# A change to a kernel

A Trainium2 kernel in raw Bass. Each change is traced through the code before it is run; then its result is given, and at the end why.

## The inputs

From the reference program:

~~~python
D_MODEL = 1024
BATCH = 1
SEQ = 128
DEPTH = 2
DEC_BATCH = 1
DEC_SEQ = 512
PAST_LEN = 128
GRID_W = 64
N_BRANCH = 4
BRANCH_W = 256
CONV_W = 3
GQA_HEADS = 4
GQA_KV_HEADS = 2
GQA_GROUP = GQA_HEADS // GQA_KV_HEADS
GQA_HEAD_DIM = 64
RET_HEADS = 4
RET_KEY_DIM = 64
RET_VAL_DIM = 64
RET_CHUNK = 128
DIFF_HEADS = 4
DIFF_HEAD_DIM = 32
Q_BLOCK = 128
ROPE_THETA = 10000.0
EPS = 1e-6
GQA_Q_W = GQA_HEADS * GQA_HEAD_DIM
GQA_KV_W = GQA_KV_HEADS * GQA_HEAD_DIM
RET_QK_W = RET_HEADS * RET_KEY_DIM
RET_V_W = RET_HEADS * RET_VAL_DIM
DIFF_QK_W = DIFF_HEADS * 2 * DIFF_HEAD_DIM
DIFF_V_W = DIFF_HEADS * 2 * DIFF_HEAD_DIM
IN_WIDTHS = (
    BRANCH_W, BRANCH_W, BRANCH_W, BRANCH_W,
    GQA_Q_W, GQA_KV_W, GQA_KV_W, BRANCH_W,
    RET_QK_W, RET_QK_W, RET_V_W, BRANCH_W,
    DIFF_QK_W, DIFF_QK_W, DIFF_V_W, BRANCH_W,
)
IN_W = sum(IN_WIDTHS)
kernel_name = "hybrid_prefix_diffusion_step"
~~~

The reference program's inputs, by name, type and shape:

~~~text
x_prompt: float32 [1, 128, 1024]
x_sample: float32 [1, 512, 1024]
cache_gqa_k: float32 [1, 2, 128, 2, 64]
cache_gqa_v: float32 [1, 2, 128, 2, 64]
cache_diff_k: float32 [1, 2, 128, 4, 2, 32]
cache_diff_v: float32 [1, 2, 128, 4, 64]
state_ret: float32 [1, 2, 2, 4, 64, 64]
c: float32 [1, 1024]
c_ctx: float32 [1024]
w_ada: float32 [2, 1024, 3072]
b_ada: float32 [2, 3072]
norm_gain: float32 [2, 1024]
w_in: float32 [2, 1024, 3840]
conv_w: float32 [2, 3, 256]
gqa_q_gain: float32 [2, 64]
gqa_k_gain: float32 [2, 64]
ret_decay: float32 [2, 2, 4]
diff_lambda: float32 [2, 4, 32]
diff_norm_gain: float32 [2, 64]
w_branch: float32 [2, 4, 256, 1024]
w_mgate: float32 [2, 1024, 4096]
w_out: float32 [2, 1024, 1024]
final_gain: float32 [1024]
~~~

## The kernel

This version passes the check below. Parts that the changes do not touch are left out, as marked.

~~~python
import math
from contextlib import ExitStack
import concourse.bass as bass
import concourse.mybir as mybir
from concourse.alu_op_type import AluOpType as ALU
ACT = mybir.ActivationFunctionType
AX = mybir.AxisListType
F32 = mybir.dt.float32
F32R = mybir.dt.float32r
P = 128
DM = 1024
KT = DM // P
DEPTH = 2
NT = 5
TOK = NT * P
HALF = TOK // 2
GRID_W = 64
RAW = 2
EARLY = 6
EARLY_SLOTS = [2, 3, 4, 5, 1]
CW = 256
WARM_ADA, WARM_TURN = 1, 2
WK = KT + 2
EPS = 1e-6
KEYS = 5 * P
CTX_KEYS = 5
O_SCALE = 2.0 ** -30
LAMBDA_INIT = [0.8 - 0.6 * math.exp(-0.3 * l) for l in range(DEPTH)]
A_BG, A_CG, A_IN, A_GATE = 0, 256, 512, 768
B_Q, B_KV, B_GATE = 1024, 1280, 1536
C_Q, C_K, C_V, C_GATE = 1792, 2048, 2304, 2560
D_Q, D_K, D_V, D_GATE = 2816, 3072, 3328, 3584
R_GAIN, R_BADA, R_CONV, R_CTX, R_C, R_END = 0, 16, 64, 76, 84, 92
C_ID, C_ONE, C_RF, C_GF, C_RB, C_GB, C_POS, C_HALF, C_END = 0, 128, 256, 384, 512, 640, 768, 772, 780
ROPE_B, ROPE_D = 4 * 2 * 64, 4 * 2 * 32
class Step:
    def __init__(self, kind, l=0, br="", t=0, h=0, n=0, kt=0, what="", part=0, comps=(), src="", col=0, branch=None,
                 c=0, blk=0, half=0, j=0, pi=0, dest="", b=0, k=0, q=0, of=None):
        self.of = of
        self.kind, self.l, self.br, self.t, self.h, self.n, self.kt = kind, l, br, t, h, n, kt
        self.what, self.part, self.comps, self.src, self.col, self.branch = what, part, comps, src, col, branch
        self.c, self.blk, self.half, self.j, self.pi, self.dest, self.b, self.k, self.q = c, blk, half, j, pi, dest, b, k, q
def spread(main, side):
    out, at = [], 0
    for i, m in enumerate(main):
        out += m
        upto = (i + 1) * len(side) // len(main)
        for s in side[at:upto]:
            out += s
        at = upto
    return out
def staged(rows):
    n = max(g for g, _, _ in rows) + 1
    out = [[] for _ in range(n)]
    for g, _, steps in sorted(rows, key=lambda r: (r[0], r[1])):
        out[g] += steps
    return out
def key_groups(l, br):
    rows = []
    for i, kt in enumerate([0, CTX_KEYS, 1, 2, 3, 4]):
        rows.append((i, 5, [Step("cat", l=l, br=br, what="k", kt=kt)]))
        rows.append((i + 1, 0, [Step("turn", l=l, br=br, what="k", kt=kt)]))
    return staged(rows)
def query_groups(l, br):
# ... lines 65 to 67 left out
    for t in range(NT):
        for h in range(4):
# ... lines 70 to 84 left out
            rows.append((e + 1, 10, [Step("comb", l=l, br=br, t=t, h=h)]))
            e += 2 if br == "B" or t == 0 else 3
            rows.append((e, 2, [Step("pt", l=l, br=br, t=t, h=h)]))
            if h == 3 and (br == "B" or t == 0):
                rows.append((e + 1, 1, [Step("pv", l=l, br=br, t=t, h=h, comps=[0, 1])]))
            elif h % 2 and br == "D" and t > 0:
# ... lines 91 to 93 left out
                rows.append((e + 3, 11, [Step("onorm", l=l, br=br, t=t, part=0)]))
                rows.append((e + 5, 11, [Step("onorm", l=l, br=br, t=t, part=1)]))
                rows.append((e + 7, 3, [Step("yturn", l=l, br=br, t=t)]))
    return staged(rows)
def retention_groups(l):
    rows = []
    for t in range(NT):
        rows.append((2 * t, 5, [Step("kdecay", l=l, t=t)]))
        rows.append((2 * t + 2, 0, [Step("delta", l=l, t=t)]))
    for i in range(3):
        rows.append((2 * NT + 2 + i, 9 * (i > 0), [Step("scan", l=l, part=i)]))
    g = 2 * NT
    for t in range(NT):
        rows.append((g, 6, [Step("qdecay", l=l, t=t)]))
        rows.append((g + 2, 3, [Step("rturn", l=l, t=t)]))
        rows.append((g + 4, 2, [Step("rscore", l=l, t=t)]))
        rows.append((g + 6, 1, [Step("rout", l=l, t=t)]))
        rows.append((g + 9, 0, [Step("oturn", l=l, br="C", t=t)]))
        rows.append((g + 9, 7, [Step("onorm", l=l, br="C", t=t, part=0)]))
        rows.append((g + 10, 8, [Step("onorm", l=l, br="C", t=t, part=1)]))
        rows.append((g + 12, 4, [Step("yturn", l=l, br="C", t=t)]))
        g += 4
    return staged(rows)
def make_plan():
    plan = []
    n_chunk = [0]
    def chunk(l, src, col, branch=None):
        c = Step("load", l=l, n=n_chunk[0], src=src, col=col, branch=branch)
        n_chunk[0] += 1
        return c
    def pieces(c):
        return [Step("split", l=c.l, n=c.n, part=i, of=c) for i in range(4 if c.branch is None else 5)]
    order = [0, 4, 1, 5, 2, 6, 3, 7]
    early = [Step("asplit", l=0, c=c, q=1) for c in order]
    later = [(l, g, kh) for l, g in ((0, 4), (0, 5), (1, 0), (1, 1), (1, 2), (1, 3), (1, 4), (1, 5)) for kh in range(2)]
    for l in range(DEPTH):
        phases = []
        def ysplits(br):
            return [Step("ysplit", l=l, br=br, half=h) for h in range(2)]
        def tok(src, col, dest):
            c = chunk(l, src, col)
            return c, [[Step("ztok", l=l, n=c.n, t=t, dest=dest)] for t in range(NT)]
        def wide(src, ca, cb, lone):
            if src == "w_out" and n_chunk[0] % 2:
                ca, cb = cb, ca
            (a, name_a), (b, name_b) = ca, cb
            a, b = chunk(l, src, a), chunk(l, src, b)
            kind = "out" if src == "w_out" else "ztok"
            names = [name_a, name_b] if a.n % 2 == 0 else [name_b, name_a]
            one = lambda c, name: [Step(kind, l=l, n=c.n, t=lone, dest=name, q=c.col // CW if kind == "out" else 0)]
            two = [[Step(kind, l=l, n=a.n, j=b.n, pi=1, t=t, dest=name_a, what=names, q=min(a.col, b.col) // CW if kind == "out" else 0)]
                   for t in range(NT) if t != lone]
            out = []
            for k, u in enumerate([one(a, name_a)] + two + [one(b, name_b)]):
                c = {0: a, NT: b}.get(k)
                out += [[("chunk", c, 1, 0.5)] * (c is not None) + [Step("pass", l=l, n=u[0].n, q=0, of=u[0])], [Step("pass", l=l, n=u[0].n, q=1, of=u[0])], u]
            return out
        def feat(col, dest):
            c = chunk(l, "w_in", col)
            return c, [[Step("zfeat", l=l, n=c.n, blk=b, half=h, dest=dest)] for b in range(2) for h in range(2)]
        def gates(i, pi, q):
            c = chunk(l, "w_mgate", i * DM + q * CW, branch=i)
            return c, [[Step("gate", l=l, n=c.n, blk=b, half=h),
                        Step("branch", l=l, n=c.n, blk=b, half=h, j=2 * q + b, pi=pi)]
                       for b in range(2) for h in range(2)]
        p1 = wide("w_in", (D_K, "dk"), (D_Q, "dq"), 0) if l else [tok("w_in", D_K, "dk"), tok("w_in", D_Q, "dq")]
        pa = [feat(A_CG, "cg"), feat(A_IN, "in")]
        p2 = [tok("w_in", D_V, "dv"), feat(D_GATE, "gate"), feat(A_GATE, "agate"), feat(A_BG, "bg")]
        p3 = [gates(0, 0, q) for q in range(4)]
        p4 = wide("w_in", (B_KV, "bkv"), (B_Q, "bq"), 4)
        p4b = [feat(B_GATE, "gate")]
        p5 = [gates(3, 1, q) for q in range(4)]
        p6 = wide("w_in", (C_K, "ck"), (C_Q, "cq"), 0)
        p6b = [tok("w_in", C_V, "cv"), feat(C_GATE, "gate")]
        p7 = [gates(1, 2, q) for q in range(4)]
        p8 = [gates(2, 3, q) for q in range(4)]
        p9 = wide("w_out", (0, ""), (CW, ""), 0) + wide("w_out", (2 * CW, ""), (3 * CW, ""), 4)
        def units(ch):
            out = []
            for c, us in ch:
                for k, u in enumerate(us):
                    out += [[("chunk", c, 2, 1)] * (k == 0) + [Step("pass", l=l, n=c.n, q=0, of=u[0])], [Step("pass", l=l, n=c.n, q=1, of=u[0])], u]
            return out
        def pair(two):
            (ck, _), (cq, _) = two
            k, q = units(two[:1]), units(two[1:])
            k[0][0], q[0] = ("chunk", ck, 1, 1), q[0][1:]
            q[9] = [("chunk", cq, 1, 1)] + q[9]
            kt, qt = ([sum(x[3 * t:3 * t + 3], []) for t in range(NT)] for x in (k, q))
            out = [kt[0]]
            for t in range(NT - 1):
                out += [kt[t + 1], qt[t]]
            return out + [qt[NT - 1]]
        body = []
        flat = lambda groups: [s for g in groups for s in g]
        if l == 0:
            def quarter(j):
                return [Step("adat", l=0, c=order[2 * j + 1]), *[Step("warm", part=WARM_TURN - (j < 3))] * (j > 1), Step("scales", l=0, part=j), Step("hquarter", l=0, part=j)]
            for i, c in enumerate(order):
                body += [early[i]]
                body += [Step("hstat", l=0, t=i - 1)] * (i in (1, 2)) + [Step("xscale", l=0, t=i - 2)] * (i in (2, 3))
                body += [Step("hturn", l=0, t=0)] * (i == 3)
                if i % 2:
                    body += [Step("adat", l=0, c=order[i - 1])]
                elif i:
                    body += quarter(i // 2 - 1)
                body += [Step("hearly", l=0, t=1)] * (i == 4)
                body += [Step("ada", l=0, c=c, of=early[i])] + [Step("warm", part=WARM_ADA)] * (i in (5, 6))
            first = pieces(p1[0][0])
            for piece in first:
                piece.k = 1
            body += [p1[0][0]] + [Step("xfirst", l=0, t=2)] + first[:2] + quarter(3) + first[2:]
            second = Step("hturn", l=0, t=1, part=1)
            body += [Step("lowpart", of=piece) for piece in first[:2]] + [second] + [Step("lowpart", of=piece) for piece in first[2:]]
            body += [Step("hround", l=0, t=1, of=second), Step("hstat", l=0, t=2), Step("xscale", l=0, t=2)]
        if l == 0:
            for i, unit in enumerate(pair(p1)):
                body += unit + [Step("xfirst", l=0, t=t) for t in (3, 4)] * (i == 0)
                if i in (1, 3, 5):
                    t = 2 + i // 2
                    body += [Step("hturn", l=l, t=t)] + [Step("hstat", l=l, t=t + 1), Step("xscale", l=l, t=t + 1)] * (t + 1 < NT)
        else:
            plan[plan.index("next")] = ("chunk", p1[0][0][1], 0, 0, "now")
            p1[0] = p1[0][1:]
            for i in range(NT + 1):
                body += flat(p1[3 * i:3 * i + 3])
                if i < 3:
                    body += [Step("xscale", l=l, t=4)] * (i == 1) + [Step("hturn", l=l, t=2 + i)]
        body += [Step("decays", part=0)] * (l == 0)
        u = units(pa)
        for t in range(1, NT):
            u[2 * t - 1] = u[2 * t - 1] + [Step("vec", l=l, br="D", t=t, part=1)]
        if l == 0:
            u[4] = u[4] + [Step("decays", part=1)]
            for i in range(4 * DEPTH):
                u[8 + 2 * i] = u[8 + 2 * i] + [Step("mask", l=i // 4, h=i % 4)]
        body += flat(u[:3]) + spread(u[3:], key_groups(l, "D"))
        m = units(p2) + units(p3)
        bg = 15 + 2 * 12
        for i in range(6):
            m[1 + 2 * i] = m[1 + 2 * i] + [Step("conv", l=l, b=i // 3, part=i % 3)]
        for b in range(2):
            m[bg + 2 + 2 * b] = m[bg + 2 + 2 * b] + [Step("conv", l=l, b=b, part=3)]
        m[bg + 11] = m[bg + 11] + [Step("convend", l=l, b=b, half=h) for h in range(2) for b in range(2)] + ysplits("A")
        body += spread(m, query_groups(l, "D"))
        p4[0] = p4[0] + ysplits("D")
        for t in range(NT + 1):
            body += flat(p4[3 * t:3 * t + 3])
            body += [Step("vec", l=l, br="B", t=i, part=p) for i, p in (((t - 2, 1), (t - 1, 0)) if t < NT - 1 else ((2, 1), (3, 0)) if t == NT else ()) if i >= 0]
        m = units(p4b) + units(p5)
        m[0] = [("chunk", p4b[0][0], 1, 1)] + m[0][1:]
        for i, t, part in ((0, NT - 2, 1), (1, NT - 1, 0), (5, NT - 1, 1)):
            m[i] = m[i] + [Step("vec", l=l, br="B", t=t, part=part)]
        body += flat(m[:12]) + spread(m[12:], key_groups(l, "B") + query_groups(l, "B"))
        u = p6 + units(p6b)
        u[0] = u[0] + ysplits("B")
        body += flat(u[:33])
        body += spread(u[33:] + units(p7), retention_groups(l))
        u = units(p8)
        u[0] = ysplits("C") + [Step("gate_out", l=l)] + u[0]
        for t in range(NT):
            u[2 + 7 * t] = u[2 + 7 * t] + [Step("xload", l=l, t=t)]
        for c in range(2):
            u[36 + 4 * c] = u[36 + 4 * c] + [Step("gate_in", l=l, c=c)]
        for t in range(2):
            u[45 + t] = u[45 + t] + [Step("msplit", l=l, t=t)]
        body += flat(u)
        u = p9
        outs = [u[3 * i + 2][0] for i in range(2 * NT + 2)]
        for i, s in enumerate(outs):
            at = 3 * (i + (i <= NT + 1)) + 2
            u[at] = u[at] + [Step("square", l=l, t=s.t, q=s.q, of=s)]
        for t in (2, 3, 4):
            u[3 * (t - 2) + 2] = u[3 * (t - 2) + 2] + [Step("msplit", l=l, t=t)]
        if l + 1 < DEPTH:
            ahead, u[33] = u[33][0], u[33][1:]
            u[32] = [u[32][0], ("chunk", ahead[1], 0, 0, "now")] + u[32][1:]
            early = Step("hturn", l=1, t=1, part=1)
            u[35] = [u[35][0], Step("hround", l=1, t=1, of=early), "next"] + u[35][1:]
        u, last = flat(u[:21]), u[21:]
        body += u
        for t in range(NT):
            turned = l + 1 < DEPTH and t >= 2
            body += [Step("xscale", l=l + 1, t=0)] * (turned and t == 2)
            body += flat(last[3 * t:3 * t + 3])
            body += [Step("xscale", l=l + 1, t=t - 1)] * turned + [Step("hturn", l=l + 1, t=0)] * (turned and t == 2) + [early] * (turned and t == 3)
            if l + 1 < DEPTH:
                body += [Step("scales", l=l + 1)] * (t == 0) + [Step("hstat", l=l + 1, t=t)]
                body += [Step("xout", l=l, t=t)]
            else:
                body += [Step("ynorm", l=l, t=t - 1, part=0)] * (t > 0)
                body += [Step("ynorm", l=l, t=t - 1, part=1)] * (0 < t < NT - 1) + [Step("ystat", l=l, t=t)]
                body += [Step("ynorm", l=l, t=i, part=p) for i, p in ((t - 1, 1), (t, 0), (t, 1))] * (t == NT - 1)
        plan += body
    chunks = [e[1] for e in plan if isinstance(e, tuple)]
    nxt = {c.n: d for c, d in zip(chunks, chunks[1:])}
    out, due, passes = [], [], 0
    for e in plan:
        if isinstance(e, tuple):
            _, c, delay, gap, *now = e
            host = (c.src == "w_in" and c.col in (B_GATE, C_V, C_GATE)) or c.branch in (1, 2) or \
                (c.src == "w_out" and c.col == CW)
            if later and host:
                l, a, kh = later.pop(0)
                load = Step("asplit", l=l, c=a, half=kh)
                due.append((passes + delay + 1, load))
                due += [(passes + 7 + 1 * i, Step("adav", l=l, c=a, half=kh, part=i, of=load)) for i in range(4)]
                due += [(passes + 13 + i, Step("adas", l=l, c=a, half=i)) for i in range(2 * kh)]
            if c.n in nxt:
                if now:
                    group = pieces(nxt[c.n])
                    for piece in group:
                        piece.k = 1
                    out += [nxt[c.n]] + group + [Step("lowpart", of=piece) for piece in group]
                    continue
                due.append((passes + delay, nxt[c.n]))
                for i, piece in enumerate(pieces(nxt[c.n])):
                    piece.k = 1
                    at = passes + delay + int(gap * i)
                    due += [(at, piece), (at + 1 * (delay > 1), Step("lowpart", of=piece))]
            continue
        out.append(e)
        if e.kind == "pass":
            passes += 1
            out += [s for at, s in due if at == passes]
            due = [(at, s) for at, s in due if at > passes]
    assert not later and not due
    return number(out)
def number(plan):
    n = dict.fromkeys(("big", "big_act", "out", "bk", "tg", "tp", "hturn", "to", "sc", "maps", "exps", "rscore",
                       "adat", "adav", "adas", "pieces", "raw", "pow", "es", "head", "comb", "cat", "hstat", "ysplit", "msplit", "mod",
                       "square", "qturn", "kdecay", "qdecay", "ada", "asplit", "vec", "bkd"), 0)
    raw_total = [0] * EARLY
    chunk_used, first_piece = {}, {}
    pieces_of, es_turn, head_to, qslot_sc, last_big = {}, {}, {}, {}, {}
    raws, comb_of, v_tiles, z_tiles = {}, {}, {}, {}
    for s in plan:
        k = s.kind
        s.before = dict(n)
        if k in ("load", "asplit"):
            s.slot = EARLY_SLOTS[n["asplit"] % 5] if s.q == 1 else n["raw"] % RAW
            s.last = raws.get(s.slot)
            raws[s.slot] = s
            raw_total[s.slot] += 0 if k == "load" and s.n == 0 else 32 if k == "load" and s.branch is not None else 16
            s.raw_target = raw_total[s.slot]
            n["raw"] += s.q != 1
            if k == "asplit":
                s.a = n["asplit"]
                n["asplit"] += 1
        if k == "split":
            s.rows = (2 * s.part, 2 * s.part + 2)
            s.used = chunk_used.get(s.n - 2)
            n["pieces"] += 1
            s.of.last_piece = s.piece = n["pieces"]
            if s.part == 0:
                first_piece[s.n] = n["pieces"] - 1
            pieces_of[s.n] = n["pieces"]
        if k == "adav":
            n["adav"] += 2
            s.of.last_use = n["adav"]
        if k == "adas":
            n["adas"] += 1
            s.sc_exp, s.sc_sm = n["exps"], n["rscore"]
        if k == "ada":
            s.a = n["ada"]
            n["ada"] += 1
            assert s.of.a == s.a
        if k in ("ztok", "zfeat", "gate", "out"):
            s.big = n["big"]
            s.bank = s.big % 2
            s.pieces = pieces_of[s.n]
            new = s.j if s.pi and k in ("ztok", "out") else s.n
            s.pieces = pieces_of[new]
            s.first = s.n not in chunk_used
            s.piece0 = first_piece[new] if new not in chunk_used else None
            s.bank_free = last_big.get(s.bank)
            n["big"] += 1
            chunk_used[s.n] = (n["big"], chunk_used.get(s.n, (0, 0))[1])
            if s.pi and k in ("ztok", "out"):
                chunk_used[s.j] = (n["big"], 0)
            if k == "out":
                n["out"] += 1
                last_big[s.bank] = ("out", n["out"])
            else:
                n["big_act"] += 1
                for dest in s.what if k == "ztok" and s.pi else [s.dest]:
                    if k == "ztok" and dest in ("dk", "dq", "bkv", "bq"):
                        z_tiles[(s.l, "D" if dest[0] == "d" else "B", s.t)] = n["big_act"]
                if k == "ztok" and s.dest in ("dv", "bkv"):
                    v_tiles[(s.l, "D" if s.dest == "dv" else "B", s.t)] = n["big_act"]
                last_big[s.bank] = ("act", n["big_act"])
        if k in ("branch", "ada"):
            s.bk_evac, s.bk_tg = n["bkd"], n["mod"]
            if k == "branch":
                s.bk = n["bk"]
                s.pieces = pieces_of[s.n]
                n["bk"] += 1
                chunk_used[s.n] = (chunk_used[s.n][0], n["bk"])
            if k == "branch" and s.pi == 0:
                n["mod"] = n["tg"]
            else:
                n["bkd"] += 1
        if k == "gate" or (k == "zfeat" and s.dest in ("gate", "agate")):
            s.tg = n["tg"]
            n["tg"] += 1
        if k == "branch":
            s.tg = n["tg"] - 1
            if s.pi == 0:
                n["mod"] = n["tg"]
        if k in ("turn", "pt", "hturn", "rturn") and not (k == "turn" and s.br == "B" and s.what == "q"):
            s.tp = n["tp"]
            s.tp_h = n["hturn"]
            n["tp"] += 1
        if k == "hturn":
            s.of = s
            n["hturn"] += 1
        if k in ("pv", "oturn", "yturn", "delta", "rout", "adat") or (k == "turn" and s.br == "B" and s.what == "q"):
            s.to = n["to"]
            n["to"] += 1
        if k in ("map", "rscore"):
            s.sc = n["sc"]
            s.sc_exp, s.sc_sm = n["exps"], n["rscore"]
            n["sc"] += 1
            if k == "map":
                s.map = n["maps"]
                n["maps"] += 1
                s.exp = n["exps"]
                n["exps"] += len(s.comps)
                s.es = n["es"]
                n["es"] += len(s.comps)
                s.e_at = [(s.es + c) % (4 if s.br == "D" else 2) for c in range(len(s.comps))]
                assert all(at in es_turn for at in s.e_at) or s.l == 0 and s.br == "D" and s.t == 0
                s.e_free = [es_turn.pop(at, 0) for at in s.e_at]
            else:
                n["rscore"] += 1
        if k in ("comb", "pt", "pv"):
            mine = [m for m in plan if m.kind == "map" and (m.l, m.br, m.t, m.h) == (s.l, s.br, s.t, s.h)]
            s.es = mine[0].es
            s.e_at = sum([m.e_at for m in mine], [])
            s.exps = mine[-1].exp + len(mine[-1].comps)
        if k == "comb":
            n["comb"] += 1
            comb_of[(s.l, s.br, s.t, s.h)] = n["comb"]
        if k == "pt":
            s.head = n["head"]
            n["head"] += 1
            s.combs = comb_of[(s.l, s.br, s.t, s.h)]
            for at in s.e_at:
                es_turn[at] = n["tp"]
            s.p_slot = 0 if s.t == 0 else s.h % 2 if s.br == "D" else s.h
            s.p_at = P * s.h if s.t == 0 else 0
            s.pt_free = head_to.get(s.p_slot, 0)
        if k == "pv":
            s.turns = {m.h: m for m in plan if m.kind == "pt" and (m.l, m.br, m.t) == (s.l, s.br, s.t) and m.h // 2 in s.comps}
            s.tp_need = s.turns[s.h].tp + 1
            for m in s.turns.values():
                head_to[m.p_slot] = n["to"]
            s.v_need = max(v_tiles[(s.l, s.br, t)] for t in ([0] if s.t == 0 else range(1, NT)))
        if k == "cat":
            s.cat = n["cat"]
            s.cat_free, s.cat_free_to = n["tp"], n["to"]
            n["cat"] += 1
        if k == "turn":
            s.cat = n["cat"]
            if s.what == "q":
                s.qs = n["qturn"]
                n["qturn"] += 1
                s.q_free = qslot_sc.get(s.qs - 2, 0)
        if k == "map":
            q = [m for m in plan if m.kind == "turn" and m.what == "q" and (m.l, m.br, m.t) == (s.l, s.br, s.t)
                 and m.part == (s.h // 2 if s.br == "D" else 0)][0]
            s.qs, s.q_need = q.qs, (q.to if s.br == "B" else q.tp) + 1
            qslot_sc[s.qs] = n["sc"]
            s.k_need = max(k.tp + 1 for k in plan if k.kind == "turn" and k.what == "k" and (k.l, k.br) == (s.l, s.br))
        if k in ("hstat", "onorm", "ystat", "vec"):
            if k in ("hstat", "ystat") or (k in ("onorm", "vec") and s.part == 0):
                n["pow"] += 1
            s.pow = n["pow"]
            if k == "vec":
                s.z_need = z_tiles[(s.l, s.br, s.t)]
            if k in ("hstat", "vec"):
                n[k] += 1
        if k in ("ysplit", "adat"):
            n[k] += 1
        if k in ("msplit", "kdecay", "qdecay", "square"):
            n[k] += 1
    o_last, fm_last = {}, 0
    outs = {(s.l, s.t): s.big + 1 for s in plan if s.kind == "out"}
    for s in plan:
        if s.kind == "square":
            s.of.squared = s.before["square"]
    pows, turned = {}, {}
    for s in plan:
        if s.kind == "split" and s.n >= 2:
            assert s.used == chunk_used[s.n - 2], s.n
        if s.kind == "yturn":
            o_last[s.t % 2] = s.to + 1
        if s.kind == "oturn":
            s.o_free = o_last.get(s.t % 2, 0)
        if s.kind == "oturn":
            fm_last = s.to + 1
# ... lines 495 to 507 left out
def build(nc, t_in, t_out, x_mid, gate_rows):
    plan = make_plan()
    ctx = ExitStack()
    with ctx:
        def sb(name, shape, dt=F32):
            return ctx.enter_context(nc.sbuf_tensor(name, shape, dt))
        def bank(name, cols=512):
            return ctx.enter_context(nc.psum_tensor(name, [P, cols], F32))
        def sem(name):
            return ctx.enter_context(nc.semaphore(name))
        h_hi = sb("h_hi", [P, KT, TOK], F32R)
        h_lo = sb("h_lo", [P, KT, TOK], F32R)
        w_raw = sb("w_raw", [P, RAW, WK, CW])
        w_hi = sb("w_hi", [P, 2, WK, CW], F32R)
        w_lo = sb("w_lo", [P, 2, WK, CW], F32R)
        merged = sb("merged", [P, KT, TOK])
        za = sb("za", [P, NT, 512])
        zv = sb("zv", [P, NT + 1, 256])
        k_at = nc.sbuf_base
        k_stack = sb("k_stack", [P, 8, 6 * P], F32R)
        ada_sum = nc.alloc_sbuf_tensor_at("ada_sum", [P, 2, 512], F32, offset=k_at + 4 * 6 * P * 4)
        early_raw = nc.alloc_sbuf_tensor_at("early_raw", [P, 3, KT, CW], F32, offset=k_at)
        q_stack = sb("q_stack", [P, 2, 4, P], F32R)
        work = sb("work", [P, 4 * TOK + 2 * TOK + 1024])
# ... lines 532 to 536 left out
        rb = sb("rb", [P, 512])
        ada_rows = sb("ada_rows", [P, CW])
        o_s = sb("o_s", [P, 2, 256])
        cst = sb("cst", [P, 256])
# ... lines 541 to 566 left out
        E, PT, CAT = 0, 4 * TOK, 6 * TOK
# ... lines 568 to 571 left out
        gate_bc = work[:, PT:PT + 2048].rearrange("p (c n) -> p c n", c=2)
        final_gain = merged[:, 0:2, :].rearrange("p a b -> p (a b)")[:, 0:DM]
        mflat = merged[:, :, :].rearrange("p a b -> p (a b)")
        x_scaled = lambda l, t: mflat[:, (t % 2) * DM:(t % 2 + 1) * DM] if l else x_res[t]
        def raw_slot(i):
            return w_raw[:, i, 0:KT, :] if i < RAW else early_raw[:, i - RAW, :, :] if i < 5 else mflat[:, 0:KT * CW].rearrange("p (k n) -> p k n", k=KT)
        def ada_half(s):
            return raw_slot(s.slot).rearrange("p (a b) n -> p a (b n)", b=2)
        def raw_rows(s):
            a, b = s.rows
            return raw_slot(s.of.slot)[:, a:b, :] if b <= KT else w_raw[:, s.of.slot, a:b, :]
        hf = [mflat[:, 2 * DM:3 * DM], mflat[:, 3 * DM:4 * DM]]
        squares = mflat[:, 4 * DM:5 * DM]
        cond = cond_w[:, 0:2 * KT].rearrange("p (k c) -> p k c", c=2)
        o_fm = rb[:, 256:512]
# ... lines 587 to 597 left out
        G = [bank("G0"), bank("G1")]
        BK = bank("BK")
        S = bank("S", 1024)
        TP = bank("TP", 1024)
        TO = bank("TO")
# ... lines 603 to 647 left out
        def raw_chunk(s):
            w = t_in["w_ada" if s.kind == "asplit" else s.src][s.l]
            col = s.c * CW if s.kind == "asplit" else s.col
            return w[:, col:col + CW].rearrange("(k p) c -> p k c", p=P)
        block = ctx.enter_context(nc.Block())
        @block.sync
        def _(sp):
# ... lines 655 to 661 left out
            for s in plan:
                if s.kind in ("load", "asplit"):
# ... lines 664 to 677 left out
                    sp.dma_start(raw_slot(s.slot), raw_chunk(s)).then_inc(raw_in[s.slot], 16)
                    if s.kind == "load" and s.branch is not None:
                        q = (s.col % DM)
                        sp.dma_start(w_raw[:, s.slot, KT:WK, :],
                                     t_in["w_branch"][s.l, s.branch][:, q:q + CW].rearrange("(k p) c -> p k c", p=P)
                                     ).then_inc(raw_in[s.slot], 16)
                if s.kind == "xfirst":
# ... lines 685 to 701 left out
        def _(pool):
# ... lines 703 to 777 left out
            pool.wait_ge(cache_out, 16 * 6 * DEPTH)
        def kv_view(br, what, src):
            if br == "D":
                c = catb.rearrange("p (m a b d) -> p m a b d", m=8, a=2, b=2)
                if what == "k":
                    x = src.rearrange("p (m d) -> p m d", m=8).unsqueeze(2).broadcast_to([P, 8, 2, 32])
                    return x, c[:, :, 0, :, :], c[:, :, 1, :, :]
                c = catb[:, 0:512].rearrange("p (m a b d) -> p m a b d", m=4, a=2, b=2)
                x = src.rearrange("p (m d) -> p m d", m=4).unsqueeze(2).broadcast_to([P, 4, 2, 32])
                return x, c[:, :, :, 0, :], c[:, :, :, 1, :]
            if what == "k":
                c = catb[:, 0:512].rearrange("p (g w r d) -> p g w r d", g=2, w=2, r=2)
                x = src[:, 0:P].rearrange("p (g d) -> p g d", g=2).unsqueeze(2).broadcast_to([P, 2, 2, 64])
                return x, c[:, :, 0, :, :], c[:, :, 1, :, :]
            c = catb[:, 0:512].rearrange("p (h w d) -> p h w d", h=4, w=2)
            return src.rearrange("p (h d) -> p h d", h=4), c[:, :, 0, :], c[:, :, 1, :]
        def cat_source(s):
            if s.what == "k":
                return kc[:, :] if s.kt == 0 else za[:, 0 if s.kt == CTX_KEYS else s.kt, 256:512]
            return za[:, s.t, 128 * s.part:128 * s.part + 128] if s.br == "D" else za[:, s.t, 0:256]
        def cat_tile(s):
            return s.t if s.what == "q" else 0 if s.kt == CTX_KEYS else s.kt
        def e_slot(i):
            return work[:, E + i * TOK:E + (i + 1) * TOK]
        def p_slot(m):
            at = (PT, PT + TOK, E + 2 * TOK, E + 3 * TOK)[m.p_slot] + m.p_at
            return work[:, at:at + (P if m.t == 0 else TOK)]
        def y_source(br):
            return merged[:, 2:4, :] if br == "A" else gy[:, :, :]
        A_SLOT = {"bg": 0, "cg": 2, "in": 4, "agate": 6}
        @block.scalar
        def _(act):
            steps = [0]
            def after(ins):
                steps[0] += 1
                ins.then_inc(act_step, 1)
                act.wait_ge(act_step, steps[0])
            act.wait_ge(cols_ready, 1)
            nc.scalar.activation(tanh_c, cols[:, R_CTX:R_END], ACT.Tanh, scale=0.5).then_inc(tanh_done, 1)
            for s in plan:
# ... lines 818 to 853 left out
                elif k == "square":
                    act.wait_ge(x_added, s.of.before["out"] + 1)
                    act.wait_ge(yl_done, s.before["ysplit"])
                    act.wait_ge(sq_done, NT + s.before["square"])
                    width = CW * (1 + s.of.pi)
                    nc.scalar.activation(gflat[:, 0:width], x_res[s.t][:, s.q * CW:s.q * CW + width], ACT.Square,
                                         accum_out=qsum[:, s.t, s.q:s.q + 1]).then_inc(sq_done, 1)
                elif k == "hquarter":
# ... lines 862 to 874 left out
                elif k == "hturn" and (s.l, s.t) != (0, 0):
# ... lines 876 to 887 left out
                    ins.then_inc(tp_evac, 1)
                if k == "hround" or k == "hturn" and (s.l, s.t) != (0, 0) and s.part == 0:
                    done = s.l * NT + s.t
                    act.wait_ge(tp_evac, s.of.tp + 1)
# ... lines 892 to 896 left out
                if k in ("ztok", "zfeat", "gate"):
# ... lines 898 to 908 left out
                    if k == "zfeat" and s.dest == "gate":
                        act.wait_ge(yl_done, s.before["ysplit"])
                    if k == "gate" or s.dest in ("gate", "agate"):
                        if s.tg >= 2:
                            act.wait_ge(tg_used, s.tg - 1)
                    act.wait_ge(big_done, s.big + 1)
                    if k == "ztok":
                        t = s.t
                        dests = s.what if s.pi else [s.dest]
                        for i, dest in enumerate(dests):
                            z = g[:, CW * i:CW * i + CW]
                            if dest == "bkv":
                                nc.scalar.activation(za[:, t, 256:384], z[:, 0:P], ACT.Copy)
# ... lines 922 to 965 left out
                elif k == "map":
# ... lines 967 to 971 left out
                    for i, c in enumerate(s.comps):
                        if s.e_free[i]:
                            act.wait_ge(tp_done, s.e_free[i])
                        col = (s.es + i) % 8
                        if s.t == 0:
                            src, dst = S[:, 512 * i:512 * i + P], e_slot(s.e_at[i])[:, 0:P]
                        else:
                            src = S[:, :].rearrange("p (a n) -> p a n", a=2)[:, :, 0:HALF]
                            dst = e_slot(s.e_at[i]).rearrange("p (a n) -> p a n", a=2)
                        nc.scalar.activation(dst, src, ACT.Exp, bias=neg_max[:, col:col + 1],
                                             accum_out=e_sum[:, col:col + 1]).then_inc(exp_done, 1)
                elif k == "pt":
                    n = P if s.t == 0 else TOK
# ... lines 985 to 1006 left out
        def _(dve):
            steps = [0]
            def after(*ins):
                for i in ins:
                    i.then_inc(dve_step, 1)
                steps[0] += len(ins)
                dve.wait_ge(dve_step, steps[0])
            V = nc.vector
            def ask_rstd(s, src, m, width, scratch, eps=EPS):
                after(V.tensor_tensor(scratch, src, src, ALU.mult))
                dve.wait_ge(pow_done, s.pow - 1)
                after(V.tensor_reduce(msq[:, 0:m], scratch, AX.X, ALU.add))
                V.tensor_scalar(st[:, 0:m], msq[:, 0:m], 1.0 / width, eps, ALU.mult, ALU.add).then_inc(pow_ask, 1)
# ... lines 1020 to 1031 left out
            for s in plan:
# ... lines 1033 to 1062 left out
                if k == "ada":
                    dve.wait_ge(ada_used, s.a + 1)
                    dve.wait_ge(to_done, s.before["to"])
                    V.tensor_copy(ada_rows[:, :], BK[:, 0:CW]).then_inc(bk_evac, 1)
                elif k == "adat":
                    dve.wait_ge(to_done, s.to + 1)
# ... lines 1069 to 1102 left out
                elif k == "hstat":
# ... lines 1104 to 1106 left out
                    else:
                        dve.wait_ge(sq_done, NT + s.before["square"])
                        after(V.tensor_reduce(ssum[:, s.t:s.t + 1], qsum[:, s.t, :], AX.X, ALU.add))
                    V.tensor_scalar(st[:, s.t:s.t + 1], ssum[:, s.t:s.t + 1], 1.0 / DM, EPS, ALU.mult, ALU.add).then_inc(pow_ask, 1)
                elif k == "xscale":
                    dve.wait_ge(pow_done, s.pow)
# ... lines 1113 to 1133 left out
                elif k == "hturn" and (s.l, s.t) != (0, 0):
# ... lines 1135 to 1145 left out
                    ins.then_inc(h_half, 1)
                if k == "hround" or k == "hturn" and (s.l, s.t) != (0, 0) and s.part == 0:
                    done = s.l * NT + s.t
                    dve.wait_ge(hh_done, done + 1)
                    V.tensor_tensor(h_lo[:, :, s.t * P:(s.t + 1) * P], hf[s.t % 2].rearrange("p (k n) -> p k n", k=KT),
                                    h_hi[:, :, s.t * P:(s.t + 1) * P].bitcast(F32), ALU.subtract).then_inc(hl_done, 1)
                if k == "zfeat" and s.dest in ("gate", "agate"):
# ... lines 1153 to 1155 left out
                    V.scalar_tensor_tensor(out=dst, in0=tg[:, s.tg % 2, :], scalar=1.0, in1=dst, op0=ALU.add,
                                           op1=ALU.mult).then_inc(tg_used, 1)
                elif k == "branch":
                    half = slice(s.half * HALF, (s.half + 1) * HALF)
                    dve.wait_ge(bk_done, s.bk + 1)
# ... lines 1161 to 1231 left out
                elif k == "map":
                    dve.wait_ge(sc_done, s.sc + 1)
                    col, n = s.es % 8, len(s.comps)
                    if s.t == 0:
                        V.tensor_reduce(neg_max[:, col:col + n], S[:, :].rearrange("p (a n) -> p a n", a=2)[:, 0:n, 0:P], AX.X, ALU.max,
                                        negate=True).then_inc(max_ready, 1)
                    else:
                        V.tensor_reduce(neg_max[:, col:col + 1], S[:, :].rearrange("p (a n) -> p a n", a=2)[:, :, 0:HALF], AX.XY, ALU.max,
                                        negate=True).then_inc(max_ready, 1)
                elif k == "comb":
                    col, n = s.es % 8, P if s.t == 0 else TOK
                    inv = e_inv[:, s.t % 2, s.h, :]
                    dve.wait_ge(exp_done, s.exps)
                    if s.br == "B":
                        after(V.reciprocal(inv[:, 0:1], e_sum[:, col:col + 1]))
                        V.tensor_scalar(e_slot(s.e_at[0])[:, 0:n], e_slot(s.e_at[0])[:, 0:n], inv[:, 0:1], None, ALU.mult).then_inc(comb_done, 1)
                        continue
                    r = ratio[:, s.h:s.h + 1]
                    after(V.reciprocal(inv, e_sum[:, col:col + 2]))
                    after(V.scalar_tensor_tensor(out=r, in0=e_sum[:, col:col + 1], scalar=inv[:, 1:2],
                                                 in1=neg_lam[:, s.l:s.l + 1], op0=ALU.mult, op1=ALU.mult))
                    V.scalar_tensor_tensor(out=e_slot(s.e_at[0])[:, 0:n], in0=e_slot(s.e_at[1])[:, 0:n], scalar=r, in1=e_slot(s.e_at[0])[:, 0:n],
# ... lines 1254 to 1301 left out
                elif k == "delta":
                    dve.wait_ge(tp_done, s.before["tp"])
                    dve.wait_ge(to_done, s.to + 1)
                    src = TO[:, 0:256].rearrange("p (h n) -> p h n", h=4)
                    if s.t == 0:
                        V.tensor_copy(ctx_state, src).then_inc(to_evac, 1)
                    else:
                        c = s.t - 1
                        todo = ([(0, 64, c + 1)] if c < 3 else []) + ([(64, 128, c - 1)] if c > 0 else [])
                        for a, b, to in todo:
                            ins = V.tensor_copy(states[a:b, to, :, :], src[a:b, :, :])
                        ins.then_inc(to_evac, 1)
                elif k == "scan":
# ... lines 1315 to 1343 left out
                elif k == "out":
# ... lines 1345 to 1347 left out
                    if s.before["out"] >= 2:
                        dve.wait_ge(x_added, s.before["out"] - 1)
                    width = CW * (1 + s.pi)
                    half = slice(s.q * CW, s.q * CW + width)
                    tmp = (ra, rb)[s.big % 2][:, 0:width]
                    V.tensor_tensor(tmp, G[s.bank][:, 0:width], gate_bc[:, 0 if s.t == 0 else 1, half], ALU.mult).then_inc(out_evac, 1)
                    dve.wait_ge(out_evac, s.before["out"] + 1)
                    V.tensor_tensor(x_res[s.t][:, half], x_res[s.t][:, half], tmp, ALU.add).then_inc(x_added, 1)
                elif k == "ystat":
                    dve.wait_ge(pow_done, s.pow - 1)
                    dve.wait_ge(sq_done, NT + s.before["square"])
                    after(V.tensor_reduce(ssum[:, s.t:s.t + 1], qsum[:, s.t, :], AX.X, ALU.add))
                    V.tensor_scalar(st[:, s.t:s.t + 1], ssum[:, s.t:s.t + 1], 1.0 / DM, EPS, ALU.mult, ALU.add).then_inc(pow_ask, 1)
                elif k == "ynorm":
                    dve.wait_ge(pow_done, s.pow)
# ... lines 1363 to 1367 left out
        def _(pe):
            mm = nc.tensor.matmul
            def tp_free(s):
                if s.tp:
                    pe.wait_ge(tp_evac, s.tp)
                if s.tp_h:
                    pe.wait_ge(h_half, s.tp_h)
# ... lines 1375 to 1377 left out
            for s in plan:
                k = s.kind
                if k in ("pass", "ztok", "zfeat", "gate", "out"):
# ... lines 1381 to 1390 left out
                    else:
                        pe.wait_ge(hl_done, NT * (s.l + 1))
                    pe.wait_ge(hi_done, s.pieces if s.piece0 is None or i else s.piece0 + 1)
                    w = s.n % 2
                    token = s.kind in ("ztok", "out")
# ... lines 1396 to 1406 left out
                    for kt in range(KT):
# ... lines 1408 to 1412 left out
                        elif token:
                            ins = mm(g[:, 0:CW], a[:, kt, t], b[:, w, kt, :], start=first, stop=last)
                        else:
                            ins = mm(g[:, 0:HALF], a[:, w, kt, c], b[:, kt, half], start=first, stop=last)
                    if i == 2:
                        ins.then_inc(big_done, 1)
                if k == "branch":
                    if s.bk_evac:
                        pe.wait_ge(bk_evac, s.bk_evac)
# ... lines 1422 to 1432 left out
                if k == "warm":
                    for _ in range(s.part):
                        mm(G[1][:, 0:CW], ident, cst[:, :], start=True, stop=True)
                if k == "ada":
                    if s.bk_evac:
# ... lines 1438 to 1442 left out
                    for kt in range(KT):
                        r = 32 * (kt % 4)
                        ins = mm(BK[r:r + 32, 0:CW], cond_w[:, 2 * kt:2 * kt + 32], raw[:, kt, :], start=kt < 4, stop=kt >= 4, tile_position=(0, r))
                    ins.then_inc(ada_used, 1)
                elif k == "adat":
# ... lines 1448 to 1550 left out
                elif k == "rturn":
                    tp_free(s)
                    pe.wait_ge(qdec_done, NT * s.l + s.t + 1)
                    for i in range(8):
                        src = catb[:, i * P:(i + 1) * P] if i < 4 else za[:, s.t, (i - 4) * P:(i - 3) * P]
                        ins = nc.tensor.transpose(TP[:, i * P:(i + 1) * P], src, ident)
                    ins.then_inc(tp_done, 1)
                elif k == "rscore":
# ... lines 1559 to 1585 left out
INS = ["x_prompt", "x_sample", "cache_gqa_k", "cache_gqa_v", "cache_diff_k", "cache_diff_v", "state_ret", "c", "c_ctx",
       "w_ada", "b_ada", "norm_gain", "w_in", "conv_w", "gqa_q_gain", "gqa_k_gain", "ret_decay", "diff_lambda",
       "diff_norm_gain", "w_branch", "w_mgate", "w_out", "final_gain"]
OUTS = [("y_prompt", (1, P, DM)), ("y_sample", (1, 4 * P, DM)), ("gqa_k", (1, DEPTH, P, 2, 64)), ("gqa_v", (1, DEPTH, P, 2, 64)),
# ... lines 1590 to 1610 left out
def kernel(**inputs):
# ... lines 1612 to 1617 left out
    t_in = {n: nc.dram_tensor("in_" + n, a.shape, F32, kind="ExternalInput").ap() for n, a in arrays.items()}
    t_out = {n: nc.dram_tensor("out_" + n, shape, F32, kind="ExternalOutput").ap() for n, shape in OUTS}
    x_mid = nc.dram_tensor("x_mid", (NT * P, DM), F32, kind="Internal").ap()
    gate_rows = nc.dram_tensor("gate_rows", (DEPTH, 2, DM), F32, kind="Internal").ap()
# ... lines 1622 to 1625 left out
~~~

## The check

Each version is built for the chip and then run in the instruction-level simulator with its race detector on. The run must end, and the outputs must be finite and agree with the reference within bounds. A version can fail by a data race, a semaphore race, a deadlock, NaN or inf, wrong values, a read of memory that it has not written, or a refusal by the build. The simulator fills memory that was never written with NaN and refuses most reads of bytes that still belong to an earlier tile.

## Change 1, to the kernel above

~~~diff
--- before.py
+++ after.py
@@ -291,7 +291,7 @@
     for e in plan:
         if isinstance(e, tuple):
             _, c, delay, gap, *now = e
-            host = (c.src == "w_in" and c.col in (B_GATE, C_V, C_GATE)) or c.branch in (1, 2) or \
+            host = (c.src == "w_in" and c.col in (A_BG, C_V, C_GATE)) or c.branch in (1, 2) or \
                 (c.src == "w_out" and c.col == CW)
             if later and host:
                 l, a, kh = later.pop(0)
~~~

### Trace

1. The diff has one hunk, in `make_plan`. The set of chunks that host a deferred ada load loses `B_GATE` and gains `A_BG`. Touched through `later.pop(0)`: the steps `asplit`, `adav` and `adas`, the raw slots, `raw_in`, and the buffer `ada_sum`.

2. Which items move? `later` has 16 entries. The old layer 0 hosts are B_GATE, C_V, C_GATE, four of branch 1, four of branch 2 and `w_out` at CW, 12 in all. The new ones are A_BG, C_V, C_GATE and the same nine, again 12. Layer 1 takes the last four: A_BG, C_V, C_GATE and the first branch 1 chunk. A_BG therefore takes (0,4,0) and later (1,4,0), and every other item keeps its host. `assert not later and not due` holds.

3. Does an `adas` reach bank S during the D scores? `range(2*kh)` is empty for kh=0. The `adas` of g=4 still comes with kh=1 at C_V. No new use of S appears, so this closes.

4. Do the raw slots break? A_BG comes through `units`, delay 2: the next load is at pass P+2, the `asplit` at P+3 and the load after that at P+10. `n["raw"] % RAW` alternates: load slot a, asplit slot b, load slot a, then slot b at about P+18. The `adav` steps are at P+7 to P+10, before slot b comes round. `s.last` and `last_use` are computed from the new plan, and `raw_target` too. The counts adapt. The wait lines on the SP queue are left out, but nothing printed contradicts them.

5. Where does `adav` fall? `m = units(p2) + units(p3)`: dv gives 15 groups and each feat 12, so A_BG starts at m[39] of 51+48 = 99. Unit k carries passes 2k+1 and 2k+2, so P+7 is at m[48], P+8 at m[49], P+9 at m[51] and P+10 at m[52].

6. What runs beside it? `spread(m, query_groups(l, "D"))` interleaves the D queries over all 99 groups. At m[48] roughly half of them are out. With roughly half of the groups out, maps of t=3 and t=4 are still to come. D `map` steps are issued on both sides of all four `adav` steps.

7. What bytes does the ada work hold? `ada_sum` is `[P, 2, 512]` at `offset=k_at + 4 * 6 * P * 4`, that is 12288 bytes into `k_stack`. One `k_stack` row of 6*P floats is 3072 bytes, so `ada_sum` covers row 4 in full and 1024 bytes of row 5.

8. Are those rows live for D? `kv_view` for D keys views `catb` with `m=8`: eight key components, and the stack has 8 rows. For B the keys are `g=2, w=2`, four rows. Rows 4 to 7 are thus free in the B and retention phases, where every old host lay, and occupied in the D phase. Layer 0 and layer 1 both fill the keys before the D queries (`k_need` is the maximum over all key turns), and no key turn refills them between `adav` and the later maps.

9. Could ordering still separate the accesses? Suppose `adav` runs on the DVE. The DVE `map` step waits `sc_done >= s.sc + 1`, so earlier PE reads precede its write. The reverse direction remains: the next PE `map` carries `sc_exp`, the exps of earlier maps, which depend on `max_ready` from before the `adav`. It also carries `q_need` and `k_need`, both PE turns. None of these quantities counts `adav`. Apart from the copies in `s.before`, the `n["adav"]` count goes only into `last_use` for the raw slot. The Trainium skill's overview says the engines run in parallel and synchronize only through semaphores, so a DVE write of `ada_sum` and a following PE read of row 4 or 5 might be unordered. An incidental chain through `comb_done` or a weight piece may cover some of the four parts, less plausibly all. The `adav` body and the PE map body are left out.

10. If every pair were ordered by chance, the D scores of the heads that use rows 4 and 5 would still be computed from partial ada sums instead of keys from about t=3 on. Those are finite but wrong.

11. Does the sum survive until C_V? B keys need only rows 0 to 3, so it does. Nothing here creates a new wait cycle: the asplit and adav depend on earlier work only.

12. Weighing: the overlap of `ada_sum` with live D keys is certain in both layers. The race detector would meet the unordered DVE or Pool write against PE reads in layer 0 before any output is compared. A data race is forecast, with wrong values as the fallback.

Verdict before the run: it fails with a data race (chance of passing: 4 in 100).

### Result

The version read memory that it had not written, or went out of bounds.

~~~text
RuntimeError: Attempt to read data for sbuf tensor k_stack (id: 14) accessed memory that's potentially conflicting with
  - ada_sum_49 (line 528, 
~~~

## Why change 1 failed

Another version passed the same check. Against the failing version:

~~~diff
--- before.py
+++ after.py
@@ -291,7 +291,7 @@
     for e in plan:
         if isinstance(e, tuple):
             _, c, delay, gap, *now = e
-            host = (c.src == "w_in" and c.col in (A_BG, C_V, C_GATE)) or c.branch in (1, 2) or \
+            host = (c.src == "w_in" and c.col in (C_V, C_GATE)) or (c.branch == 3 and c.col % DM == CW) or c.branch in (1, 2) or \
                 (c.src == "w_out" and c.col == CW)
             if later and host:
                 l, a, kh = later.pop(0)
~~~

The rule comes from the check and the message: most reads of bytes that belong to another tensor are refused. `ada_sum` is placed at `offset=k_at + 4 * 6 * P * 4`, 12288 bytes into `k_stack`. Its 4096 bytes cover row 4 (3072 bytes) and 1024 bytes of row 5. The D keys fill eight components (`m=8` in `kv_view`); B keys form four.

With `A_BG` as host, the first `adav` steps fall at P+7 to P+10, at m[48], m[49], m[51] and m[52] of the 99 groups over which `query_groups(l, "D")` is spread. The D keys were turned earlier and are not refilled. The `adav` steps write partial sums there, and a later D `map`, likely in layer 0, reads `k_stack` and is refused.

The repair replaces `A_BG` by `(c.branch == 3 and c.col % DM == CW)`. That chunk lies in `p5`, after every D map, beside B work on rows 0 to 3. The host count stays at 12 in layer 0, so `later` still empties. This cures the overlap by moving the write; the aliasing stays. In the original kernel the host `B_GATE` in `p4b` gave the same protection.

A chip would be harmed: by the printed addresses the keys are overwritten, and the scores would use ada sums (not run).

The trace in hindsight. Steps 7 and 8 found the overlap; the conversion into a result went wrong. Step 9 spent its effort on whether a semaphore orders the write and the read, and step 12 ranked "a data race" first with "wrong values as the fallback". Step 10 assumed that an ordered read would return "finite but wrong" data. The check as printed says the simulator "refuses most reads of bytes that still belong to an earlier tile", and `ada_sum` and `k_stack` are separate names over one range. Step 8 had also noted that no key turn refills the rows, so the first later read of row 4 or 5 that is ordered after the write and touches the overwritten bytes is refused. Step 12 called the overlap certain and still ranked a possible race above the fault that follows from it. Step 8 also said that every old host lay in the B and retention phases. That is false: the branch 2 hosts and the `w_out` host lie in `p8` and `p9`, after retention. The slip does not change the outcome, because those places also come after the layer's last D map.

Step 9 supposed the DVE for `adav`, while step 12 wrote "DVE or Pool"; neither was established. The race it named is not shown by this run. The passing version shows no such race under the detector: its `adav` steps come after the last D map.

To carry over. When a change moves a step that writes a buffer placed by offset inside another, list which rows of the outer buffer are still to be read at the new place. If no write under the outer name comes between, and the read is ordered after the write, expect the ownership refusal.
